# A change to a kernel

A Trainium2 kernel in raw Bass. Each change is traced through the code before it is run; then its result is given, and at the end why.

## The inputs

From the reference program:

~~~python
D_MODEL = 1024
BATCH = 1
SEQ = 512
DEPTH = 2
GLA_HEADS = 4
GLA_DK = 64
GLA_DV = 128
GLA_RANK = 16
GLA_TAU = 16.0
GLA_CHUNK = 64
DIFF_HEADS = 4
DIFF_DH = 64
DIFF_DV = 2 * DIFF_DH
Q_BLOCK = 128
REL_BUCKETS = 32
REL_MAX_DIST = 128
N_GROUPS = 4
EXPERTS_PER_GROUP = 8
N_EXPERTS = N_GROUPS * EXPERTS_PER_GROUP
TOP_K = 2
D_EXPERT = D_MODEL // 2
RMS_EPS = 1e-6
GLA_QK_W = GLA_HEADS * GLA_DK
GLA_V_W = GLA_HEADS * GLA_DV
DIFF_QK_W = DIFF_HEADS * 2 * DIFF_DH
DIFF_V_W = DIFF_HEADS * DIFF_DV
IN_SPLITS = (GLA_QK_W, GLA_QK_W, GLA_V_W, GLA_V_W, GLA_RANK, GLA_RANK,
             DIFF_QK_W, DIFF_QK_W, DIFF_V_W, D_MODEL, D_MODEL)
D_IN = GLA_QK_W * 2 + GLA_V_W * 2 + GLA_RANK * 2 + DIFF_QK_W * 2 + DIFF_V_W + D_MODEL * 2
HEAD_DIM = 64
D_MIX = D_MODEL
N_Q_HEADS = 8
N_KV_HEADS = 2
GQA_GROUP = N_Q_HEADS // N_KV_HEADS
ATTN_W = N_Q_HEADS * HEAD_DIM
KV_W = N_KV_HEADS * HEAD_DIM
N_SG_HEADS = 4
SG_W = N_SG_HEADS * HEAD_DIM
SG_CHUNK = 128
N_CONV_GROUPS = 4
def setup_inputs(seed=0):
    out = dict(first_inputs(seed))
    for name, value in second_inputs(seed + 1).items():
        if name != "x":
            out[name + "_2"] = value
    return out
def setup_inputs(seed=0):
    import zlib
    import numpy as np
    out = dict(_drawn_inputs(seed))
    spreads = {}
    factors = {'gla_b_up': 4.742,
     'gla_norm_g': 3.679,
     'diff_qnorm_g': 7.592,
     'diff_knorm_g': 8.0,
     'diff_lambda': 5.028,
     'diff_subnorm_g': 3.385,
     'b_router_group': 8.0,
     'b_router_expert': 5.876,
     'norm1_g_2': 3.873,
     'q_norm_g_2': 8.0,
     'k_norm_g_2': 8.0,
     'sg_norm_g_2': 8.0,
     'norm2_g_2': 5.01}
    for name, (base, spread) in spreads.items():
        noise = np.random.default_rng([zlib.crc32(name.encode()), seed]).standard_normal(out[name].shape)
        drawn = base * np.exp(spread * noise) if base else spread * noise
        out[name] = __import__('jax').numpy.asarray(drawn.astype(out[name].dtype))
    for name, factor in factors.items():
        out[name] = (out[name] * factor).astype(out[name].dtype)
    return out
~~~

## The kernel

This version passes the check below. Parts that the changes do not touch are left out, as marked.

~~~python
import math
from contextlib import ExitStack
import numpy as np
import concourse.bass as bass
from concourse import mybir
ALU = mybir.AluOpType
ACT = mybir.ActivationFunctionType
F32R = mybir.dt.float32r
F32 = mybir.dt.float32
I32 = mybir.dt.int32
AX_X = mybir.AxisListType.X
P = 128
D = 1024
KD = D // P
SEQ = 512
NT = SEQ // P
# ... lines 17 to 58 left out
    def __init__(self, sem, per, credit=0):
        self.sem, self.per, self.credit, self.given = sem, per, credit, 0
    def more(self, k=1):
        self.given += k
        return k
    def at(self, step, n):
        return step * self.per + (self.credit + n)
class Tickets:
    def __init__(self, order, done, freed):
        self.index = {name: n for n, (name, *_) in enumerate(order)}
        self.order, self.done, self.freed = order, done, freed
        count, last, self.nth, self.banks, self.priors = {}, {}, {}, {}, {}
        for n, (name, who, *bank) in enumerate(order):
            count[who] = count.get(who, 0) + 1
            self.nth[name] = count[who]
            self.banks[name] = bank[0] if bank else n % 8
            self.priors[name] = last.get(self.banks[name])
            last[self.banks[name]] = name
    def bank(self, name):
        return self.banks[name]
    def prior(self, name):
        return self.priors[name]
    def done_at(self, step, name):
        return self.done.at(step, self.index[name] + 1)
    def by(self, name):
        return self.freed[self.order[self.index[name]][1]]
    def freed_at(self, step, name):
        return self.by(name).at(step, self.nth[name])
def late_ada(i):
    return 4 + i // 2 if i % 2 == 0 and i < 16 else None
def branch(i):
    j, m = divmod(i - 2, 8)
# ... lines 91 to 95 left out
def order_a():
    t = [(("ada", 0), "V"), (("ada", 1), "V"), (("n1",), "V"), (("ada", 2), "V"), (("ada", 3), "V")] + [(("par",), "V"), (("adt", 0), "V"), (("nb",), "V"), (("lr",), "A"), (("gk", 0), "A")]
    t += [(("z", d, p), "V", bank) for (p, d), bank in zip(((0, 0), (0, 1), (1, 0), (1, 1)), (2, 3, 4, 7))]
    t += [(("gk", 1), "A"), (("gq", 0), "A", 5), (("gq", 1), "A")]
    t += [(("gv", i), "A") for i in range(4)]
    def kt(p):
        return [(("kt", p, d), "A") for d in range(2)]
    def kv(p):
        return [(("kv", p, d, j), "V") for d in range(2) for j in range(4)]
    def a(p):
        return [(("a", p, hh, tt), "V") for tt in range(2) for hh in range(2)]
    t += kt(0) + [(("gg", 0), "A")] + kv(0) + [(("gg", 1), "A")] + a(0) + [(("gg", 2), "A"), (("gg", 3), "A")]
    t += [(("o", 0, 0), "A"), (("o", 0, 1), "A")]
    t += kt(1) + [(("gn", 0), "A"), (("gn", 1), "A"), (("dq", 0), "A")] + kv(1) + [(("dq", 1), "A")] + a(1) + [(("dq", 2), "A"), (("dq", 3), "A")]
    t += [(("o", 1, 0), "A"), (("o", 1, 1), "A")]
    for tile, sums in KEYS_VALUES:
        t += [(tile, "A")] + [(name, "A") for name in sums]
    seq = [(h, q) for h in range(HEADS) for q in range(NT)]
    for i in range(len(seq) + 2):
        if i < len(seq):
            t += [(("L", i, c), "V") for c in range(2)]
        if i >= 2:
            beside = [(("T", i - 2), "A"), (branch(i), "A" if branch(i)[0] == "ga" else "V")]
            t += beside[::-1] if i == 2 else beside
            if i == LAST_STEP:
                t += [(("on", h), "A") for h in range(HEADS - 1)]
            if (i - 2) % NT == NT - 1:
                t += [(("pv", (i - 2) // NT), "A")]
        if late_ada(i):
            t += [(("ada", late_ada(i)), "V")]
        if i == LAST_STEP - 1:
            t += [(("adt", 1), "V")]
    t += [(("gb", 0), "A"), (("on", HEADS - 1), "A")]
    t += [(("gb", m), "A") for m in range(1, 8)] + [(("yb", m), "V") for m in range(8)]
    for m in range(KD):
        t += [(("wo", m), "V", m % 2)]
        if m == 0:
            t += [(("sh",), "V", 6)]
        if m == 5:
            t += [(("tm", i), "A", (2, 3, 4, 7)[i]) for i in range(4)]
    t += [(("n2",), "V", 6), (("rt",), "V", 5)]
    t += [(("tm", 4 + i), "A", i) for i in range(4)]
    t += [(("pos",), "V", 5)]
    t += [(("yt", i), "V", i) for i in range(8)]
    return t
def kv_chunks(j):
    return [k for k in range(NCH - 1) if 2 * (k // 4) + k % 2 == j]
def blocks_a():
    b = [(("ada", j), ("ada", j), s) for j, s in enumerate((3, 4, 5, 2))]
    b += [(("lr",), ("lr",), 0), (("gqk",), ("gq", 1), 1), (("gv",), ("gv", 3), 2), (("gg",), ("gg", 3), 0), (("dq",), ("dq", 3), 1),
          (("dk",), ("dk", 3), 2), (("dv",), ("dv", 3), 0), (("ga", 0), ("ga", 3), 1), (("ada", 4), ("ada", 4), 2), (("ya",), ("ya", 7), 0)]
    b += [(("ada", j), ("ada", j), 2) for j in (5, 6, 7)] + [(("ga", 1), ("ga", 7), 1)]
    b += [(("ada", j), ("ada", j), 2) for j in (8, 9, 10, 11)] + [(("gb", 0), ("gb", 3), 1)]
    b += [(("gb", 1), ("gb", 7), 2), (("yb",), ("yb", 7), 0), (("wo", 0), ("wo", 3), 1), (("wo", 1), ("wo", 7), 2), (("rt",), ("wo", 2), 0)]
    return [(name, last, s, None) for name, last, s in b]
FILL = {0: (("cc", 0), 0, 3), 1: (("cx", 0), 0, 3), 2: (("sv", 0), 0, 2), 3: (("sv", 0), 2, 3), 4: (("sv", 1), 0, 2), 5: (("sv", 1), 2, 3),
        6: (("cc", 1), 0, 2), 7: (("cc", 1), 2, 3), 8: (("cx", 1), 0, 2), 9: (("cx", 1), 2, 3), 10: (("cb", 0), 0, 2), 11: (("cb", 0), 2, 3),
        12: (("cb", 1), 0, 2), 13: (("cb", 1), 2, 3)}
BESIDE = {3: ("ws",), 7: ("svt", 0), 8: ("svt", 1), 12: ("mix", 0), 13: ("mix", 1)}
PAIRS = 4 * NT
MIX_ORDER = (0, 1, 4, 5, 6, 7, 2, 3)
MIX_SPLIT = {15: (0, 1), 16: (4, 5, 6, 7), 17: (2,), 18: (3,)}
AHEAD = 3
def filled(j):
    return [FILL[j][0]] if j in FILL and FILL[j][2] == 3 else []
def values_of(j):
    return (j - 6) // 4 if j >= 6 and j % 4 == 2 else None
def spread_of(j):
    return values_of(j - 1) if j - 1 < PAIRS + 2 else None
def order_b():
    t = [(("par", 0), "V"), (("par", 1), "V"), (("n1",), "V"), (("nb", 0), "V")]
    t += [(("kk",), "A"), (("su", 0), "A"), (("v",), "A"), (("ss", 0), "V"), (("sw", 0), "V"), (("su", 1), "A"), (("vt",), "A")]
    t += [(("q", 0), "A"), (("rk",), "V"), (("q", 1), "A"), (("ss", 1), "V"), (("sw", 1), "V"), (("q", 2), "A"), (("ss", 2), "V"), (("sw", 2), "V")]
    t += [(("q", 3), "A"), (("ss", 3), "V"), (("sw", 3), "V"), (("k", 0), "A"), (("k", 1), "A"), (("ss", 4), "V"), (("sw", 4), "V")]
# ... lines 170 to 182 stand in the diff
    for i in range(KF):
        t += [(("ug", i), "V"), (("uv", i), "V")]
    t += [(("dn", m), "V") for m in range(KD)]
    return t
UPS = [(2 * n, 2) for n in range(KF // 2 - 1)] + [(KF - 2, 1), (KF - 1, 1)]
def blocks_b():
    b = [(("in", 1), ("su", 1), 0), (("in", 0), ("q", 3), 1), (("in", 3), ("cx", 1), 2), (("in", 2), ("cb", 1), 0)]
    b += [(("wo", 0), ("wo", 3), 1), (("wo", 1), ("wo", 7), 2)]
    b += [(("up", n), ("uv", i + c - 1), n % 3) for n, (i, c) in enumerate(UPS)]
    b += [(("dn", m), ("dn", m), s) for m, s in enumerate((0, 1, 2, 0, 1, 2, 1, 2))]
    return [(name, last, s, None) for name, last, s in b]
SPLIT_A = [("lr",), ("gqk",), ("gv",), ("gg",), ("dq",), ("dk",), ("dv",), ("ga", 0), ("ga", 1), ("gb", 0), ("gb", 1), ("yb",), ("wo", 0),
           ("wo", 1)]
SPLIT_B = [name for name, *_ in blocks_b()]
TERMS = ((0, 0), (1, 0), (0, 1))
LATE_LOW = ((0, 0), (0, 1), (1, 0))
# ... lines 199 to 210 left out
        before = [last for _, last, s, _ in self.blocks[:n] if s == self.slot(name)]
# ... lines 212 to 221 left out
def program(nc, ctx, inp, out):
    def sb(name, shape, dt=F32):
        return ctx.enter_context(nc.sbuf_tensor("s_" + name, shape, dt))
    def sem(name):
        return ctx.enter_context(nc.semaphore(name))
    psum = ctx.enter_context(nc.psum_tensor("psum", [P, 8, 512], F32))
# ... lines 228 to 235 left out
    U = sb("units", [P, 32, 512])
# ... lines 237 to 239 left out
    T = sb("temps", [P, 4, 512])
    rank_high = nc.alloc_sbuf_tensor_at("s_rank_high", [P, 512], F32R, offset=at + 2048)
    aT = sb("aT", [P, 2, NT, P])
    ident = sb("ident", [P, P])
# ... lines 244 to 318 left out
    su, sv = U[:, 7:9], U[:, 9:11].rearrange("p a (t c) -> p (a t) c", c=256)
    cb, cc = U[:, 11:13], U[:, 13:15]
    cos_t, sin_t, sv_raw = U[:, 15], U[:, 16], U[:, 15:17]
    bp = U[:, 17:21]
    bwT = [U[:, 21:25], U[:, 25:29]]
    bsb = U[:, 29, 0:256].rearrange("p (i c) -> p i c", i=2)
    gvb = U[:, 29, 256:512]
    wsT = U[:, 30].rearrange("p (h c) -> p h c", h=4)
# ... lines 327 to 335 left out
    mix = [bq[:, i, :] for i in range(4)] + [su[:, i, :] for i in range(2)] + [cb[:, i, :] for i in range(2)]
# ... lines 337 to 353 left out
    TB = Tickets(tb, sig("b_tickets_done", len(tb), len(tb)),
                 {"V": sig("b_freed_by_vector", counts(tb, "V"), KD), "A": sig("b_freed_by_scalar", counts(tb, "A"))})
# ... lines 356 to 446 left out
    def tok(t, n=1):
        return slice(t * P, (t + n) * P)
    block = ctx.enter_context(nc.Block())
    @block.sync
    def _(sp):
# ... lines 452 to 470 left out
        def expert(l, number, e, u, layer_first, pieces=range(3)):
            for j in pieces:
                s = 3 * u + j
                if layer_first:
                    sp.wait_ge(TA.done.sem, TA.done_at(l, RA.reader_last(s) if s < 3 else last_of_high[s]))
# ... lines 476 to 482 left out
        with sp.Fori(0, DEPTH) as l:
            settle(sp)
            before = sp.value_load(cells[0:1, 0:1], min_val=0, max_val=BLOCKS)
            for name, *_ in RA.blocks:
# ... lines 487 to 492 left out
                else:
                    sp.wait_ge(TA.done.sem, TA.done_at(l, reader))
# ... lines 495 to 519 left out
        with sp.Fori(0, DEPTH) as l:
            for name, *_ in RB.blocks:
# ... lines 522 to 532 left out
                else:
                    sp.wait_ge(TB.done.sem, TB.done_at(l, reader))
# ... lines 535 to 551 left out
    def _(pool):
# ... lines 553 to 633 left out
        with pool.Fori(0, DEPTH) as l:
# ... lines 635 to 649 left out
            for h in range(HEADS):
                if h >= 2:
                    low_part(5 + h)
                if h < 2:
                    pool.wait_ge(TA.done.sem, TA.done_at(l, ("o", 1, 1)))
                else:
                    pool.wait_ge(TA.by(("L", NT * (h - 1) - 1, 1)).sem, TA.freed_at(l, ("L", NT * (h - 1) - 1, 1)))
# ... lines 657 to 660 left out
            pool.wait_ge(TA.done.sem, TA.done_at(l, ("L", HEADS * NT - 1, 1)))
# ... lines 662 to 696 left out
        for l in range(DEPTH):
# ... lines 698 to 713 left out
            pool.wait_ge(TB.freed["V"].sem, TB.freed["V"].at(l, 0))
# ... lines 715 to 723 left out
            for n in range(2, len(SPLIT_B)):
                low_part(n)
                if n == 2 and l < DEPTH - 1:
                    pool.wait_ge(TB.done.sem, TB.done_at(l, ("par", 1)))
# ... lines 728 to 730 left out
    def _(pe):
# ... lines 732 to 752 left out
        pe.transpose(psum[:, 2, 0:KD], prow[0:KD, 0, :], ident[0:KD, 0:KD]).then_inc(setup_p, 1)
# ... lines 754 to 760 left out
        with pe.Fori(0, DEPTH) as l:
            pe.wait_ge(TA.freed["V"].sem, l * TA.freed["V"].per + 1)
            def opened(name):
                prior = TA.prior(name)
                if prior:
                    pe.wait_ge(TA.by(prior).sem, TA.freed_at(l, prior))
                else:
                    pe.wait_ge(TA.freed["V"].sem, l * TA.freed["V"].per + max(TA.bank(name), 1))
                return psum[:, TA.bank(name), :]
            def done(last):
                last.then_inc(TA.done.sem, TA.done.more())
# ... lines 772 to 776 left out
            def block_parts(name):
                n = SPLIT_A.index(name)
                pe.wait_ge(weights_high_a.sem, weights_high_a.at(l, n + 1))
                pe.wait_ge(weights_low_a.sem, weights_low_a.at(l, n + 1))
                return slot_parts(4 + n % 2), slot_parts(RA.slot(name))
# ... lines 782 to 979 left out
                        pe.wait_ge(TA.by(("T", j)).sem, TA.freed_at(l, ("T", j)))
# ... lines 981 to 1010 left out
            def route(k):
                pe.wait_ge(TA.by(("wo", k)).sem, TA.freed_at(l, ("wo", k)))
# ... lines 1013 to 1124 left out
        with pe.Fori(0, DEPTH) as l:
            pe.wait_ge(TB.freed["V"].sem, TB.freed["V"].at(l, 0))
            def opened(name):
                prior = TB.prior(name)
                if prior:
                    pe.wait_ge(TB.by(prior).sem, TB.freed_at(l, prior))
                return psum[:, TB.bank(name), :]
            def done(last):
                last.then_inc(TB.done.sem, TB.done.more())
            def block_parts(name):
                n = SPLIT_B.index(name)
                pe.wait_ge(weights_high.sem, weights_high.at(l, n + 1))
                k = KF if name[0] == "dn" else KD
                return (*(parts[:, s, 0:size_b(name)].rearrange("p (k n) -> p k n", k=k) for s in (4 + n % 2, RB.slot(name))), n)
            def low_of_block(w):
                pe.wait_ge(weights_low.sem, weights_low.at(l, w[2] + 1))
            def term(o, w, c0, rhs, n, terms=LATE_LOW):
                a, b = terms[n]
                if a:
                    low_of_block(w)
                for k in range(len(rhs[b])):
                    last = mm(o, w[a][:, k, c0:c0 + P], rhs[b][k], n == 0 and k == 0, n == 2 and k == len(rhs[b]) - 1)
                return last
            h_rows = tuple([x[:, k, :] for k in range(KD)] for x in h_parts)
# ... lines 1149 to 1153 left out
            def first_tiles(names, w, cols, norm):
                outs = [opened(name) for name in names]
# ... lines 1156 to 1159 left out
                for o, c0 in zip(outs, cols):
                    term(o, w, c0, h_rows, 1, TERMS)
                pe.wait_ge(h_low_b.sem, h_low_b.at(l, KD * (norm + 1)))
                for o, c0 in zip(outs, cols):
                    done(term(o, w, c0, h_rows, 2, TERMS))
# ... lines 1165 to 1170 left out
            def spread(name, at, heads):
                o = opened(name)
                for t in range(NT):
                    for c in range(heads):
                        a, width = at + heads * t + c, P // heads
                        last = mm(o[width * c:width * c + width, tok(t)], few[:, a:a + 1].to_broadcast([P, width]), ident[:], True, True)
# ... lines 1177 to 1191 left out
            for c in range(2):
                o = opened(("par", c))
                done(pe.transpose(o[:, 0:NPB[c]], prow_b[c][0:NPB[c], :], ident[0:NPB[c], 0:NPB[c]]))
            token_sums(("n1",), squares_1[0], 0)
            pe.wait_ge(inverse_made.sem, inverse_made.at(l, 1))
            spread(("nb", 0), 8, 1)
            w = block_parts(("in", 1))
# ... lines 1199 to 1204 left out
            for t in range(NT):
                last = pe.transpose(o[:, tok(t)], v_raw[:, tok(t)], ident[:])
            done(last)
            w = block_parts(("in", 0))
# ... lines 1209 to 1215 left out
            for g in range(2):
                o = opened(("k", g))
                pe.wait_ge(TB.by(("rk",)).sem, TB.freed_at(l, ("rk",)))
                for hh in range(2):
                    last = mm(o[64 * hh:64 * hh + 64, :], ident[:, 64 * g:64 * g + 64], T[:, 3, :], True, True)
# ... lines 1221 to 1224 left out
            def weighted_values(i):
                o = opened(("pv", i))
                settle(pe)
                for c in range(2):
                    last_turned = ("T", NT * i + NT - 1, c)
                    pe.wait_ge(TB.by(last_turned).sem, TB.freed_at(l, last_turned))
                if i == 0:
                    pe.wait_ge(TB.by(("vt",)).sem, TB.freed_at(l, ("vt",)))
                for k in range(NT):
                    for c in range(2):
                        last = mm(o[64 * c:64 * c + 64, :], bv[:, k, 64 * (i // 2):64 * (i // 2) + 64], bwT[c][:, k, :], k == 0, k == NT - 1)
                done(last)
            def spread_inverse(i):
                pe.wait_ge(sums_inverted.sem, sums_inverted.at(l, i + 1))
                spread(("rb", i), 176 + 8 * (i % 2), 2)
            def output_part(o, w, m, places):
                for n in places:
                    k = MIX_ORDER[n]
                    if m == 0:
                        pe.wait_ge(mix_low.sem, mix_low.at(l, n + 1))
                    for x, (a, b) in enumerate(TERMS):
                        last = mm(o, w[a][:, k, P * m:P * m + P], mix_rows[b][k], n == 0 and x == 0, n == KD - 1 and x == 2)
                return last
            for j in range(PAIRS + 3):
                if j < PAIRS:
                    i, t = divmod(j, NT)
                    if t == 0:
                        pe.wait_ge(query_made.sem, query_made.at(l, i + 1))
                    if i % 2 == 0 and t == 0:
                        pe.wait_ge(TB.by(("k", i // 2)).sem, TB.freed_at(l, ("k", i // 2)))
                    banks = [opened(("L", j, c)) for c in range(2)]
# ... lines 1256 to 1261 stand in the diff
                    name, a, b = FILL[j]
                    w = block_parts(("in", 2 if name[0] in ("sv", "cb") else 3))
                    o = opened(name) if a == 0 else psum[:, TB.bank(name), :]
                    for n in range(a, b):
                        last = term(o, w, (256 if name[0] in ("cx", "cb") else 0) + P * name[1], h_rows, n)
                    if b == 3:
                        done(last)
                if j == PAIRS + 2:
                    w = block_parts(("wo", 0))
                    low_of_block(w)
                    outs = []
# ... lines 1273 to 1287 stand in the diff
                    if kind == "ws":
                        pe.wait_ge(tables_in.sem, tables_in.at(l, 6 * 16))
                        for h in range(4):
                            last = pe.transpose(o[:, tok(h)], wsr[:, h, :], ident[:])
                    elif kind == "svt":
                        x = BESIDE[j][1]
                        pe.wait_ge(TB.by(("sv", 1)).sem, TB.freed_at(l, ("sv", 1)))
                        for y in range(2):
                            for f in range(2):
                                last = pe.transpose(o[:, 256 * y + P * f:256 * y + P * f + P], sv_raw[:, f, tok(2 * x + y)], ident[:])
                    else:
                        i = BESIDE[j][1]
                        pe.wait_ge(sv_normed.sem, sv_normed.at(l, NT))
                        pe.wait_ge(TB.by(("ws",)).sem, TB.freed_at(l, ("ws",)))
                        for t in range(NT):
                            for c in range(2):
                                h = 2 * i + c
                                last = mm(o[64 * c:64 * c + 64, tok(t)], sv[:, t, 64 * h:64 * h + 64], wsT[:, h, :], True, True)
                    done(last)
            spread_inverse(3)
            outs.append(opened(("wo", AHEAD - 1)))
            output_part(outs[AHEAD - 1], w, AHEAD - 1, range(6))
            for m in range(AHEAD):
                done(output_part(outs[m], w, m, (6, 7)))
            for m in range(AHEAD, KD):
                if m == 4:
                    w = block_parts(("wo", 1))
                fm_parts(("wo", m), w, P * (m % 4), mix_rows)
            token_sums(("n2",), squares_2[0], 1)
            pe.wait_ge(inverse_made.sem, inverse_made.at(l, 3))
            spread(("nb", 1), 8, 1)
            for n, (i, many) in enumerate(UPS):
                w = block_parts(("up", n))
# ... lines 1321 to 1328 left out
            for m in range(KD):
                w = block_parts(("dn", m))
                if m == 0:
                    o = opened(("dn", 0))
                    low_of_block(w)
# ... lines 1334 to 1340 left out
        pe.wait_ge(TB.freed["V"].sem, DEPTH * TB.freed["V"].per + KD)
        for j in range(8):
            for f in range(4):
                last = pe.transpose(psum[:, j, tok(f)], xT[:, 4 * (j % 2) + f, tok(j // 2)], ident[:])
            last.then_inc(out_turned, 1)
    @block.vector
    def _(ve):
        for s in (m_take_written, m_put_written, m_act_made, m_actT_copied, y_summed):
            ve.sem_inc(s.sem, s.credit)
        for j in range(8):
            ve.wait_ge(setup_p, 1 + j)
            ve.tensor_copy(xT[:, 4 * (j % 2):4 * (j % 2) + 4, tok(j // 2)],
                           psum[:, j, :].rearrange("p (f s) -> p f s", f=4)).then_inc(setup_v, 1)
        ve.wait_ge(setup_d, 48)
        ve.tensor_copy(U[0:BUCKETS, 3, :].rearrange("p (h m) -> p h m", h=HEADS),
                       U[0:BUCKETS, 2, 0:HEADS].rearrange("p (h c) -> p h c", c=1).to_broadcast([BUCKETS, HEADS, P])).then_inc(setup_v, 1)
# ... lines 1357 to 1361 left out
        ve.memset(sc[:, 39:40], 0.0).then_inc(TA.freed["V"].sem, 2 * NT - 1)
        with ve.Fori(0, DEPTH) as l:
# ... lines 1364 to 1367 left out
            def done(name):
                ve.wait_ge(TA.done.sem, TA.done_at(l, name))
                return psum[:, TA.bank(name), :]
# ... lines 1371 to 1405 left out
            for k in range(KD):
# ... lines 1407 to 1409 left out
                else:
                    ins.then_inc(TA.by(("nb",)).sem, TA.by(("nb",)).more())
# ... lines 1412 to 1450 left out
            def end_keys(p):
                for d in range(2):
                    ve.wait_ge(keys_queries_decayed.sem, keys_queries_decayed.at(l, 4 * p + 2 * d + 1))
                    if p:
                        ve.wait_ge(TA.done.sem, TA.done_at(l, ("kt", 0, d)))
                    n3 = kinv[:, d, p, :].rearrange("p (n c) -> p n c", c=CH)
                    ve.tensor_tensor(kend[:, d, :].rearrange("p (n c) -> p n c", c=CH), n3,
                                               dec[:, 2 * p + d, :].rearrange("p (n c) -> p n c", c=1).to_broadcast([P, NCH, CH]), ALU.mult).then_inc(end_keys_made.sem, end_keys_made.more())
            def states(p):
                if p:
                    ve.wait_ge(TA.done.sem, TA.done_at(l, ("o", 0, 1)))
# ... lines 1462 to 1475 left out
            def mask_scores(p):
                for tt in range(2):
                    for hh in range(2):
                        if p and tt == 0:
                            ve.wait_ge(TA.done.sem, TA.done_at(l, ("o", 0, hh)))
# ... lines 1481 to 1492 left out
            ve.wait_ge(TA.done.sem, TA.done_at(l, ("gv", 0)))
# ... lines 1494 to 1517 left out
            for i in range(HEADS * NT + 2):
                if i < HEADS * NT:
                    h, t = divmod(i, NT)
                    b = i % 2
                    if i >= 2:
                        ve.wait_ge(TA.done.sem, TA.done_at(l, ("T", i - 2)))
                    if t == 0:
                        ve.wait_ge(relm_in[h].sem, relm_in[h].at(l, 16))
                    for c in range(2):
                        o = done(("L", i, c))
                        settle(ve)
                        ve.tensor_tensor_reduce(pe_[:, b, c, :], o, relm[h % 2][:, 384 - P * t:896 - P * t], 1.0, -3.0e38,
                                                                      ALU.add, ALU.max, sc[:, 8 + 2 * b + c:9 + 2 * b + c]).then_inc(TA.by(("L", i, c)).sem, TA.by(("L", i, c)).more())
                    ve.wait_ge(TA.by(("L", i, 1)).sem, TA.freed_at(l, ("L", i, 1)))
# ... lines 1532 to 1565 left out
            ve.tensor_tensor(router, wview(RA, ("rt",), KD, 36), s1[:, 8:16].rearrange("p (k c) -> p k c", c=1).to_broadcast([P, KD, 36]), ALU.mult).then_inc(router_scaled.sem, router_scaled.more())
# ... lines 1567 to 1576 left out
            for m in range(KD):
                ve.scalar_tensor_tensor(out=xT[:, m, :], in0=done(("wo", m)), scalar=mod[:, 16 + m:17 + m], in1=xT[:, m, :], op0=ALU.mult, op1=ALU.add).then_inc(TA.by(("wo", m)).sem, TA.by(("wo", m)).more())
# ... lines 1579 to 1583 left out
            ve.tensor_scalar(stat[:, 0:4], done(("n2",))[:, 0:4], 1.0 / D, EPS, ALU.mult, ALU.add).then_inc(TA.by(("n2",)).sem, TA.by(("n2",)).more())
# ... lines 1585 to 1634 left out
            def pick_slots(number, e, u):
                if u >= 2:
                    ve.wait_ge(m_index_made.sem, m_index_made.at(number, u - 1))
                ve.tensor_tensor(pick[u % 2], posm[:, :, bass.ds(e, 1)].to_broadcast([P, NT, P]), iota0[:, None, :].to_broadcast([P, NT, P]), ALU.is_equal).then_inc(m_picked.sem, m_picked.more())
            def write_take(number, pairs, u):
# ... lines 1640 to 1642 left out
                ve.tensor_scalar(take_at[:, u % 2, :], psum[:, 7, 0:1], 2.0, half_row[:, 0:1], ALU.mult, ALU.add).then_inc(m_take_written.sem, m_take_written.more())
            def write_put(number, pairs, u):
                ve.wait_ge(m_index_made.sem, m_index_made.at(number, u + 1))
                ve.wait_ge(m_scattered[u % 2], pairs * 16 + (16 * (u // 2) + 32))
                ve.tensor_scalar(put_at[:, u % 2, :], psum[:, 7, 1:2], 2.0, half_row[:, 0:1], ALU.mult, ALU.add).then_inc(m_put_written.sem, m_put_written.more())
                ve.tensor_copy(gsl[:, u % 2:u % 2 + 1], psum[:, 7, 2:3]).then_inc(m_put_written.sem, m_put_written.more())
# ... lines 1649 to 1669 left out
            ve.tensor_tensor(spread, thr[:, None, 0:7].to_broadcast([P, NEXP, 7]),
                             o[:, P:P + NEXP].rearrange("p (e c) -> p e c", c=1).to_broadcast([P, NEXP, 7]), ALU.is_lt).then_inc(TA.by(("pos",)).sem, TA.by(("pos",)).more())
# ... lines 1672 to 1687 left out
            def multiply(number, u):
                ve.wait_ge(m_silu_made.sem, m_silu_made.at(number, u + 1))
                ve.wait_ge(m_act_turned.sem, m_act_turned.at(number, u - 1))
                ve.tensor_tensor(act[u], sil[u], psum[:, u, 256:512], ALU.mult).then_inc(m_act_made.sem, m_act_made.more())
            def turned_act(number, u):
                ve.wait_ge(m_act_turned.sem, m_act_turned.at(number, u + 1))
                ve.wait_ge(m_down_made.sem, m_down_made.at(number, u - 1))
                ve.tensor_copy(actT[u][:, :, :], psum[:, 4, 0:256].rearrange("p (k s) -> p k s", k=2)).then_inc(m_actT_copied.sem, m_actT_copied.more())
# ... lines 1696 to 1754 left out
        ve.wait_ge(TA.freed["V"].sem, DEPTH * TA.freed["V"].per + (2 * NT - 1))
        ve.memset(sc[:, 39:40], 0.0).then_inc(TB.freed["V"].sem, KD)
        links = [0]
        for l in range(DEPTH):
            linkB.given = 0
            for s in (TB.freed["V"], inverse_made, h_made_b, h_low_b, query_made, sv_mean, max_negated_b, sums_inverted, gated, convolved,
# ... lines 1761 to 1765 left out
            def done(name):
                ve.wait_ge(TB.done.sem, TB.done_at(l, name))
                return psum[:, TB.bank(name), :]
            def norm(which, sums, gain):
                name = ("nb", which)
# ... lines 1771 to 1822 left out
            def divide(i):
                o = done(("rb", i))
                ve.wait_ge(TB.by(("pv", i)).sem, TB.freed_at(l, ("pv", i)))
                ve.tensor_tensor(bq[:, i, :], bq[:, i, :], o, ALU.mult).then_inc(TB.by(("rb", i)).sem, TB.by(("rb", i)).more())
            for j in range(PAIRS + 3):
                if j < PAIRS:
                    i, t = divmod(j, NT)
                    b = 2 * (j % 2)
                    ve.wait_ge(TB.done.sem, TB.done_at(l, ("L", j, 1)))
                    link(ve.tensor_reduce(few[:, 152 + b:154 + b], psum[:, b:b + 2, :], AX_X, ALU.max))
                    r = 120 + 8 * i + 2 * t
                    ve.scalar_tensor_tensor(out=few[:, 156 + b:158 + b], in0=few[:, 152 + b:154 + b], scalar=-1.0, in1=few[:, r:r + 2],
                                            op0=ALU.mult, op1=ALU.mult).then_inc(max_negated_b.sem, max_negated_b.more())
                if j >= 4 and j % NT == 0:
                    i = j // NT - 1
# ... lines 1838 to 1843 stand in the diff
                    if name[0] == "cx":
                        x = name[1]
# ... lines 1846 to 1857 stand in the diff
                    o = done(name)
                    ve.tensor_tensor(T[:, 2 + x, :].rearrange("p (t s) -> p t s", t=NT), o.rearrange("p (t s) -> p t s", t=NT),
                                     bsb[:, x:x + 1, :].to_broadcast([P, NT, P]), ALU.add).then_inc(TB.by(name).sem, TB.by(name).more())
                    ve.wait_ge(TB.by(name).sem, TB.freed_at(l, name))
                    ve.wait_ge(TB.by(("su", x)).sem, TB.freed_at(l, ("su", x)))
                    ve.tensor_tensor(su[:, x, :], T[:, 2 + x, :], su[:, x, :], ALU.mult).then_inc(gated.sem, gated.more())
                if j == PAIRS + 2:
                    divide(3)
                if j == 9:
                    ve.wait_ge(sv_squared.sem, sv_squared.at(l, NT))
                    ve.tensor_scalar(few[:, 16:20], few[:, 12:16], 1.0 / 256, EPS, ALU.mult, ALU.add).then_inc(sv_mean.sem, sv_mean.more())
                if j == 10:
                    ve.wait_ge(root_taken_b.sem, root_taken_b.at(l, 7))
                    link(ve.reciprocal(few[:, 24:28], few[:, 20:24]))
                    for t in range(NT):
                        ve.scalar_tensor_tensor(out=sv[:, t, :], in0=sv[:, t, :], scalar=few[:, 24 + t:25 + t], in1=gvb, op0=ALU.mult, op1=ALU.mult).then_inc(sv_normed.sem, sv_normed.more())
                if j in (4, 11):
                    x = int(j == 11)
                    w = [par[:, PB["cw"] + 2 * tap + x:PB["cw"] + 2 * tap + x + 1] for tap in range(3)]
                    ve.wait_ge(TB.by(("cx", x)).sem, TB.freed_at(l, ("cx", x)))
                    link(ve.tensor_scalar(T[:, x, :], cc[:, x, :], w[1], None, ALU.mult))
                    link(ve.scalar_tensor_tensor(out=T[:, x, 1:SEQ], in0=cc[:, x, 0:SEQ - 1], scalar=w[0], in1=T[:, x, 1:SEQ], op0=ALU.mult, op1=ALU.add))
                    link(ve.scalar_tensor_tensor(out=T[:, x, 0:SEQ - 1], in0=cc[:, x, 1:SEQ], scalar=w[2], in1=T[:, x, 0:SEQ - 1], op0=ALU.mult, op1=ALU.add))
                if j == 15:
                    for x in range(2):
                        ve.wait_ge(TB.by(("cb", x)).sem, TB.freed_at(l, ("cb", x)))
                        ve.tensor_tensor(cb[:, x, :], T[:, x, :], cb[:, x, :], ALU.mult).then_inc(convolved.sem, convolved.more())
                for k in MIX_SPLIT.get(j, ()):
                    ve.wait_ge(mix_high.sem, mix_high.at(l, MIX_ORDER.index(k) + 1))
                    ve.tensor_tensor(h_low[:, k, :], mix[k], h_hi[:, k, :].bitcast(F32), ALU.subtract).then_inc(mix_low.sem, mix_low.more())
            for m in range(KD):
                ve.tensor_tensor(xT[:, m, :], done(("wo", m)), xT[:, m, :], ALU.add).then_inc(TB.by(("wo", m)).sem, TB.by(("wo", m)).more())
# ... lines 1890 to 1892 left out
            norm(1, ("n2",), PB["n2"])
# ... lines 1894 to 1918 left out
        for j in range(8):
            ve.wait_ge(out_turned, j + 1)
            ve.tensor_copy(flat(hT[:, 2 * (j // 2):2 * (j // 2) + 2])[:, 512 * (j % 2):512 * (j % 2) + 512], psum[:, j, :]).then_inc(out_copied, 1)
    @block.scalar
    def _(ae):
        def copy(o, i, scale=None):
            return ae.activation(o, i, ACT.Copy) if scale is None else ae.activation(o, i, ACT.Copy, scale=scale)
# ... lines 1926 to 1928 left out
        ae.activation(cact[:, :, 32], psum[:, 2, 0:KD], ACT.Silu).then_inc(setup_a, 1)
        for h in range(HEADS):
            ae.wait_ge(setup_p, 10 + h)
            copy(U[:, 8 + 2 * h:10 + 2 * h], psum[:, 2 * h:2 * h + 2, :]).then_inc(setup_a, 1)
        with ae.Fori(0, DEPTH) as l:
            settle(ae)
            before = ae.value_load(cells[0:1, 0:1], min_val=0, max_val=BLOCKS)
            def done(name):
                ae.wait_ge(TA.done.sem, TA.done_at(l, name))
                return psum[:, TA.bank(name), :]
# ... lines 1939 to 1942 left out
            def square_head(name, raw, copied=None):
# ... lines 1944 to 1946 left out
                if 2 <= k < 12:
                    ae.wait_ge(TA.done.sem, TA.done_at(l, NORMS[k - 2]))
# ... lines 1949 to 1955 left out
            def high_part(n):
# ... lines 1957 to 1959 left out
                if n:
                    last = {name: last for name, last, *_ in RA.blocks}[SPLIT_A[n - 2]] if n >= 3 else ("ada", 3 - n)
                    ae.wait_ge(TA.done.sem, TA.done_at(l, last))
                copy(high_of(n)[:, 0:size], ring[:, s, 0:size]).then_inc(weights_high_a.sem, weights_high_a.more())
            for t in range(NT):
                ae.wait_ge(TA.freed["V"].sem, l * TA.freed["V"].per + (2 * t + 1))
# ... lines 1966 to 1970 left out
            for k in range(KD):
                if k < KD - 1:
                    ae.wait_ge(h_scaled.sem, h_scaled.at(l, k + 1))
                else:
                    ae.wait_ge(TA.by(("nb",)).sem, TA.freed_at(l, ("nb",)))
# ... lines 1976 to 2002 left out
            def copy_kt(p):
                for d in range(2):
                    o = done(("kt", p, d))
                    if p:
                        ae.wait_ge(TA.done.sem, TA.done_at(l, ("kv", 0, d, 3)))
# ... lines 2008 to 2046 left out
            for i in range(HEADS * NT + 2):
# ... lines 2048 to 2053 left out
                if i == LAST_STEP - 1:
                    ae.wait_ge(TA.by(("L", 11, 1)).sem, TA.freed_at(l, ("L", 11, 1)))
                    for head in range(HEADS - 1):
                        square_head(("on", head), dq[:, head, :], ("pv", head))
                if i >= 2:
                    j = i - 2
                    def copy_turned():
                        o = done(("T", j))
                        if j >= NT:
                            ae.wait_ge(TA.done.sem, TA.done_at(l, ("pv", j // NT - 1)))
                        copy(wT[:, :, tok(j % NT)], o.rearrange("p (k s) -> p k s", k=NT)).then_inc(TA.by(("T", j)).sem, TA.by(("T", j)).more())
# ... lines 2065 to 2071 left out
                    if i == LAST_STEP:
                        ae.wait_ge(TA.by(("L", 15, 1)).sem, TA.freed_at(l, ("L", 15, 1)))
                        for head in range(HEADS - 1):
                            take_root(("on", head))
                    if j % NT == NT - 1:
                        copy(dq[:, j // NT, :], done(("pv", j // NT))).then_inc(TA.by(("pv", j // NT)).sem, TA.by(("pv", j // NT)).more())
# ... lines 2078 to 2104 left out
            squares(KD, lambda k: ae.wait_ge(TA.by(("wo", k)).sem, TA.freed_at(l, ("wo", k))), U)
            ae.wait_ge(TA.by(("n2",)).sem, TA.freed_at(l, ("n2",)))
# ... lines 2107 to 2126 left out
            def silu(number, u):
                ae.wait_ge(m_in_read[1].sem, m_in_read[1].at(number, u + 1))
                ae.wait_ge(m_act_made.sem, m_act_made.at(number, u - 1))
                ae.activation(sil[u], psum[:, u, 0:256], ACT.Silu).then_inc(m_silu_made.sem, m_silu_made.more())
            def scale_y(number, pairs, u):
# ... lines 2132 to 2134 left out
                ae.activation(ys[u], psum[:, 5 + u, :], ACT.Copy, scale=gsl[:, u:u + 1]).then_inc(m_ys_made.sem, m_ys_made.more())
# ... lines 2136 to 2155 left out
        with ae.Fori(0, DEPTH) as l:
            def done(name):
                ae.wait_ge(TB.done.sem, TB.done_at(l, name))
                return psum[:, TB.bank(name), :]
# ... lines 2160 to 2166 left out
            def high_part(n):
# ... lines 2168 to 2170 left out
                if n >= 2:
                    ae.wait_ge(TB.done.sem, TB.done_at(l, last))
# ... lines 2173 to 2175 left out
            def h_high_part(which):
                for k in range(KD):
                    if k < KD - 1:
                        ae.wait_ge(h_made_b.sem, h_made_b.at(l, (KD - 1) * which + k + 1))
                    else:
                        ae.wait_ge(TB.by(("nb", which)).sem, TB.freed_at(l, ("nb", which)))
                    copy(h_hi[:, k, :], hT[:, k, :]).then_inc(h_high_b.sem, h_high_b.more())
            def take(name, place, scale=None):
                copy(place, done(name), scale).then_inc(TB.by(name).sem, TB.by(name).more())
            def take_head(x):
                name = ("kk",) if x == 0 else ("q", x - 1)
                o = done(name)
                if x >= 2:
                    ae.wait_ge(TB.done.sem, TB.done_at(l, ("ss", x - 2)))
                ae.activation(T[:, x % 2, :], o, ACT.Square).then_inc(head_squared_b.sem, head_squared_b.more())
                if x == 0:
                    take(name, T[:, 3, :], par[:, PB["kn"]:PB["kn"] + 1])
                else:
                    take(name, bq[:, x - 1, :], sc[:, 7:8])
# ... lines 2195 to 2197 left out
            squares(squares_1, lambda k: ae.wait_ge(TB.freed["V"].sem, TB.freed["V"].at(l, k + 1 - KD)))
# ... lines 2199 to 2202 left out
            take(("su", 0), su[:, 0, :])
            take(("v",), v_raw)
            head_root(0)
            take(("su", 1), su[:, 1, :])
            take(("vt",), bv[:, :, :].rearrange("p t c -> p (t c)"))
# ... lines 2208 to 2214 left out
            for g in range(2):
                take(("k", g), bk[:, g, :])
            head_root(3)
            head_root(4)
            high_part(3)
            for j in range(PAIRS + 3):
                if j < PAIRS:
                    i, t = divmod(j, NT)
                    b = 2 * (j % 2)
                    ae.wait_ge(max_negated_b.sem, max_negated_b.at(l, j + 1))
                    for c in range(2):
                        if j >= 2:
                            ae.wait_ge(TB.done.sem, TB.done_at(l, ("T", j - 2, c)))
                        r = 120 + 8 * i + 2 * t + c
# ... lines 2229 to 2237 stand in the diff
                    i, t = divmod(j - 2, NT)
                    o = done(("T", j - 2, 0))
# ... lines 2240 to 2245 stand in the diff
                    x = BESIDE[j][1]
                    take(BESIDE[j], U[:, 9 + x, :])
                    ae.wait_ge(TB.by(BESIDE[j]).sem, TB.freed_at(l, BESIDE[j]))
                    for t in (2 * x, 2 * x + 1):
                        ae.activation(v_raw[:, 256 * (t % 2):256 * (t % 2) + 256], sv[:, t, :], ACT.Square, accum_out=few[:, 12 + t:13 + t]).then_inc(sv_squared.sem, sv_squared.more())
                if j == 9:
                    ae.wait_ge(sv_mean.sem, sv_mean.at(l, 1))
                    ae.activation(few[:, 20:24], few[:, 16:20], ACT.Sqrt).then_inc(root_taken_b.sem, root_taken_b.more())
                if j == 10:
                    high_part(4)
                if j == PAIRS + 1:
                    high_part(5)
                for k in MIX_SPLIT.get(j, ()):
                    if k == 0:
                        ae.wait_ge(TB.done.sem, TB.done_at(l, ("cb", 1)))
                    if k < 4:
                        ae.wait_ge(TB.by(("rb", k)).sem, TB.freed_at(l, ("rb", k)))
# ... lines 2263 to 2266 left out
                    copy(h_hi[:, k, :], mix[k]).then_inc(mix_high.sem, mix_high.more())
            def wo_added(k):
                if k == 4:
                    high_part(6)
                ae.wait_ge(TB.by(("wo", k)).sem, TB.freed_at(l, ("wo", k)))
            squares(squares_2, wo_added)
            take_root(("n2",), 4, (0, 4))
# ... lines 2274 to 2299 left out
    for s, who in ((linkA, "A"), (linkB, "B")):
# ... lines 2301 to 2328 left out
~~~

## The check

Each version is built for the chip and then run in the instruction-level simulator with its race detector on. The run must end, and the outputs must be finite and agree with the reference within bounds. A version can fail by a data race, a semaphore race, a deadlock, NaN or inf, wrong values, a read of memory that it has not written, or a refusal by the build. The simulator fills memory that was never written with NaN and refuses most reads of bytes that still belong to an earlier tile.

## Change 1, to the kernel above

~~~diff
--- before.py
+++ after.py
@@ -170,13 +170,13 @@
     for j in range(PAIRS + 3):
         if j < PAIRS:
             t += [(("L", j, c), "A", 2 * (j % 2) + c) for c in range(2)]
-        if spread_of(j) is not None:
-            t += [(("rb", spread_of(j)), "V", 6)]
-        t += [(name, "V" if name[0] == "cx" else "A", 7) for name in filled(j)]
         if values_of(j) is not None:
             t += [(("pv", values_of(j)), "A", 6)]
         if 2 <= j < PAIRS + 2:
             t += [(("T", j - 2, 0), "A", 4), (("T", j - 2, 1), "V", 5)]
+        if spread_of(j) is not None:
+            t += [(("rb", spread_of(j)), "V", 6)]
+        t += [(name, "V" if name[0] == "cx" else "A", 7) for name in filled(j)]
         if j in BESIDE:
             t += [(BESIDE[j], "V" if BESIDE[j][0] == "mix" else "A", 6)]
     t += [(("rb", 3), "V", 7)] + [(("wo", m), "V", m % 6) for m in range(KD)] + [(("n2",), "V"), (("nb", 1), "V")]
@@ -1256,6 +1256,15 @@
                     for c in range(2):
                         rows = slice(64 * c, 64 * c + 64)
                         done(mm(banks[c], bq[rows, i, tok(t)], bk[rows, i // 2, :], True, True))
+                if values_of(j) is not None and j < PAIRS + 2:
+                    weighted_values(values_of(j))
+                if 2 <= j < PAIRS + 2:
+                    for c in range(2):
+                        o = opened(("T", j - 2, c))
+                        pe.wait_ge(TB.by(("L", j - 2, c)).sem, TB.freed_at(l, ("L", j - 2, c)))
+                        for k in range(NT):
+                            last = pe.transpose(o[:, tok(k)], bp[:, 2 * (j % 2) + c, tok(k)], ident[:])
+                        done(last)
                 if spread_of(j) is not None:
                     spread_inverse(spread_of(j))
                 if j in FILL:
@@ -1273,15 +1282,8 @@
                     for m in range(AHEAD - 1):
                         outs.append(opened(("wo", m)))
                         output_part(outs[m], w, m, range(6))
-                if values_of(j) is not None:
+                if j == PAIRS + 2:
                     weighted_values(values_of(j))
-                if 2 <= j < PAIRS + 2:
-                    for c in range(2):
-                        o = opened(("T", j - 2, c))
-                        pe.wait_ge(TB.by(("L", j - 2, c)).sem, TB.freed_at(l, ("L", j - 2, c)))
-                        for k in range(NT):
-                            last = pe.transpose(o[:, tok(k)], bp[:, 2 * (j % 2) + c, tok(k)], ident[:])
-                        done(last)
                 if j in BESIDE:
                     kind = BESIDE[j][0]
                     o = opened(BESIDE[j])
@@ -1838,6 +1840,12 @@
                     a = 8 * (i % 2)
                     ve.wait_ge(TB.by(("L", j - 1, 1)).sem, TB.freed_at(l, ("L", j - 1, 1)))
                     ve.reciprocal(few[:, 176 + a:184 + a], few[:, 160 + a:168 + a]).then_inc(sums_inverted.sem, sums_inverted.more())
+                if 2 <= j < PAIRS + 2:
+                    i, t = divmod(j - 2, NT)
+                    o = done(("T", j - 2, 1))
+                    if i and t == 0:
+                        ve.wait_ge(TB.done.sem, TB.done_at(l, ("pv", i - 1)))
+                    ve.tensor_copy(bwT[1][:, :, tok(t)], o.rearrange("p (k s) -> p k s", k=NT)).then_inc(TB.by(("T", j - 2, 1)).sem, TB.by(("T", j - 2, 1)).more())
                 if spread_of(j) is not None:
                     divide(spread_of(j))
                 for name in filled(j):
@@ -1846,12 +1854,6 @@
                         o = done(name)
                         ve.wait_ge(TB.by(("cc", x)).sem, TB.freed_at(l, ("cc", x)))
                         ve.tensor_tensor(cc[:, x, :], cc[:, x, :], o, ALU.mult).then_inc(TB.by(name).sem, TB.by(name).more())
-                if 2 <= j < PAIRS + 2:
-                    i, t = divmod(j - 2, NT)
-                    o = done(("T", j - 2, 1))
-                    if i and t == 0:
-                        ve.wait_ge(TB.done.sem, TB.done_at(l, ("pv", i - 1)))
-                    ve.tensor_copy(bwT[1][:, :, tok(t)], o.rearrange("p (k s) -> p k s", k=NT)).then_inc(TB.by(("T", j - 2, 1)).sem, TB.by(("T", j - 2, 1)).more())
                 if j in BESIDE and BESIDE[j][0] == "mix":
                     x = BESIDE[j][1]
                     name = ("mix", x)
@@ -2229,9 +2231,6 @@
                         s = 160 + 8 * (i % 2) + 2 * t + c
                         ae.activation(bp[:, b + c, :], psum[:, b + c, :], ACT.Exp, bias=few[:, 156 + b + c:157 + b + c], scale=few[:, r:r + 1],
                                       accum_out=few[:, s:s + 1]).then_inc(TB.by(("L", j, c)).sem, TB.by(("L", j, c)).more())
-                for name in filled(j):
-                    if name[0] != "cx":
-                        take(name, {"cc": cc, "cb": cb, "sv": sv_raw}[name[0]][:, name[1], :])
                 if values_of(j) is not None:
                     take(("pv", values_of(j)), bq[:, values_of(j), :])
                 if 2 <= j < PAIRS + 2:
@@ -2240,6 +2239,9 @@
                     if i and t == 0:
                         ae.wait_ge(TB.done.sem, TB.done_at(l, ("pv", i - 1)))
                     copy(bwT[0][:, :, tok(t)], o.rearrange("p (k s) -> p k s", k=NT)).then_inc(TB.by(("T", j - 2, 0)).sem, TB.by(("T", j - 2, 0)).more())
+                for name in filled(j):
+                    if name[0] != "cx":
+                        take(name, {"cc": cc, "cb": cb, "sv": sv_raw}[name[0]][:, name[1], :])
                 if j in BESIDE and BESIDE[j][0] == "ws":
                     take(("ws",), wsT.rearrange("p h c -> p (h c)"))
                 if j in BESIDE and BESIDE[j][0] == "svt":
~~~

### Trace

1. Hunks in order.
- `order_b`: per trip, from L, rb, filled, pv, T, BESIDE to L, pv, T, rb, filled, BESIDE. Banks stay explicit: L 0-3, T 4/5, pv/rb/BESIDE 6, filled 7.
- PE, first part: `weighted_values` (for j < 18) and the T transposes move ahead of `spread_inverse` and FILL.
- PE, second part: the old places go; only j = 18 keeps `weighted_values` after the wo parts.
- Vector: the copy into `bwT[1]` moves ahead of `divide` and the cx multiply.
- Scalar: the cc/cb/sv `take` moves behind the pv take and the `bwT[0]` copy.

2. Does the TB.done count still match PE issue order? `done_at` is the list index plus one. At j=0 PE signals L, L, cc0. At j=6: L, L, pv0, T(4,0), T(4,1); the FILL part (0,2) signals nothing. At j=7: L, L, T(5,0), T(5,1), rb0, cc1, svt0. The list gives the same sequences. At j=18 the list holds only pv3, then rb3. PE opens wo0 and wo1 without `done`, then signals pv3, and `spread_inverse(3)` signals rb3. The counts agree.

3. Do the freed counts match? A tickets at j=7: L, L, T(5,0), cc1, svt0; Scalar does exps, copy, take cc1, take svt0. At j=6: L, L, pv0, T(4,0), the same in code. V tickets at j=7: T(5,1), rb0; Vector copies, then divides. At j=9: T(7,1), cx1, matched. At j=12, T(10,1) then mix0, matched. The last trips, 17 and 18, give T(15) and pv3. The nth values hold.

4. Do banks or priors shift? Default banks use `n % 8`, but every moved ticket names its bank and the list length is unchanged, so n2 and nb keep their index. Bank 6 has pv at 6, 10, 14, 18, rb at 7, 11, 15 and BESIDE at 3, 7, 8, 12, 13; pv and rb never share a trip, and rb precedes BESIDE at 7 as before. Banks 7, 4 and 5 keep their chains.

5. Could PE now stall for ever in the earlier T? At j it needs T(j-3,c) freed, which comes from trip j-1 of Scalar and Vector, and L(j-2,c) freed, from Scalar trip j-2. Scalar's exp at j waits for T(j-2,c) done, which PE signals in trip j after only those older events. Scalar trip j-1 also contains its filled take, but that follows the T copy, and T's free needs only the copy. No cycle there.

6. Does pv0 come too early? At j=6 it waits for both T(3,c) frees, made in trip 5. Scalar and Vector copy T(4) at j=6 only after `done_at(l, ("pv", i - 1))`, here pv0. PE issues pv0 before T(4), so `bwT` is read before it is overwritten and neither wait blocks. pv1 and pv2 at 10 and 14 repeat this; pv3 at 18 needs T(15), copied at 17.

7. rb0 at j=7 waits for `sums_inverted` 1, from Vector trip 4, and for bank 6's pv0 free, from Scalar trip 6. `divide(0)` waits for rb0 done and pv0 freed. svt0 then waits for the divide. Vector reaches it after T(5,1), which PE has already signalled. rb1 and rb2 use reciprocals of trips 8 and 12.

8. FILL dependencies: cx0 at PE j=1 needs cc0 freed by Scalar j=0. sv0 at j=2 needs cx0 freed by Vector j=1. cx1 opens at j=8 after cc1, freed by Scalar j=7, where T(5,0) ahead of it is available. cb0 opens at 10 after cx1, Vector trip 9. A group split over two trips keeps bank 7 to itself, so T and pv do not clear its bits: the Trainium skill's PSUM page limits the `first_mm` clearing to the output's own bank and quadrants.

9. Do later waits lose cover? Vector's cc product waits for cc's free; convolution at 4 and 11 waits for cx; svt waits for sv1. `h_hi` rewriting at 15 waits for cb1 done, the last FILL, still issued at 13. `high_part(4)` at 10 and `high_part(5)` at 17 follow readers cx1 and cb1, at 9 and 13. Scalar's sv_mean wait at 9 needs Vector trip 9, which needs T(7,1) and cx1, neither dependent on later Scalar work. The bodies of `high_part` and the low parts are partly left out; the printed waits of `high_part` use ticket names.

10. Operands and engines of the moved instructions are unchanged. The riskiest move is the `bwT` copies against the earlier pv, closed by the `("pv", i - 1)` wait together with PE issuing pv first. All three engines and the ticket list move consistently, so the forecast is that the check is passed.

Verdict before the run: it passes the check (chance of passing: 95 in 100).

### Result

The version passed the check. It also gave the right result on a Trainium2 chip.

## Why change 1 passed

A near version deadlocked:

~~~text
DeadlockException: Deadlock detected!
simulate(): machine quiescent with 15 timeline(s) still parked — deadlock:
  Core 0: ACT waits for PE, PE waits for ACT.
  The program has branches, so an instruction said to be still to come may never run.
  Core 0: ACT is stuck at I-13702 (Activation, kernel.py:2233): b_tickets_done (
~~~

From that version to this one (the hunks that bear on the fault; 3 others are left out):

~~~diff
--- before.py
+++ after.py
@@ -172,14 +171,14 @@
         if j < PAIRS:
             t += [(("L", j, c), "A", 2 * (j % 2) + c) for c in range(2)]
-        if j in BESIDE:
-            t += [(BESIDE[j], "V" if BESIDE[j][0] == "mix" else "A", 4)]
-        t += [(name, "V" if name[0] == "cx" else "A", FILL_BANK[name]) for name in filled(j)]
+        if values_of(j) is not None:
+            t += [(("pv", values_of(j)), "A", 6)]
+        if 2 <= j < PAIRS + 2:
+            t += [(("T", j - 2, 0), "A", 4), (("T", j - 2, 1), "V", 5)]
         if spread_of(j) is not None:
             t += [(("rb", spread_of(j)), "V", 6)]
-        if values_of(j) is not None:
-            t += [(("pv", values_of(j)), "A", 6 + values_of(j) // 2)]
-        if 2 <= j < PAIRS + 2:
-            t += [(("T", j - 2, 0), "A", 4), (("T", j - 2, 1), "V", 5)]
-    t += [(("rb", 3), "V", 6)] + [(("wo", m), "V", m % 6) for m in range(KD)] + [(("n2",), "V"), (("nb", 1), "V")]
+        t += [(name, "V" if name[0] == "cx" else "A", 7) for name in filled(j)]
+        if j in BESIDE:
+            t += [(BESIDE[j], "V" if BESIDE[j][0] == "mix" else "A", 6)]
+    t += [(("rb", 3), "V", 7)] + [(("wo", m), "V", m % 6) for m in range(KD)] + [(("n2",), "V"), (("nb", 1), "V")]
     for i in range(KF):
         t += [(("ug", i), "V"), (("uv", i), "V")]
@@ -1258,4 +1257,32 @@
                         rows = slice(64 * c, 64 * c + 64)
                         done(mm(banks[c], bq[rows, i, tok(t)], bk[rows, i // 2, :], True, True))
+                if values_of(j) is not None and j < PAIRS + 2:
+                    weighted_values(values_of(j))
+                if 2 <= j < PAIRS + 2:
+                    for c in range(2):
+                        o = opened(("T", j - 2, c))
+                        pe.wait_ge(TB.by(("L", j - 2, c)).sem, TB.freed_at(l, ("L", j - 2, c)))
+                        for k in range(NT):
+                            last = pe.transpose(o[:, tok(k)], bp[:, 2 * (j % 2) + c, tok(k)], ident[:])
+                        done(last)
+                if spread_of(j) is not None:
+                    spread_inverse(spread_of(j))
+                if j in FILL:
+                    name, a, b = FILL[j]
+                    w = block_parts(("in", 2 if name[0] in ("sv", "cb") else 3))
+                    o = opened(name) if a == 0 else psum[:, TB.bank(name), :]
+                    for n in range(a, b):
+                        last = term(o, w, (256 if name[0] in ("cx", "cb") else 0) + P * name[1], h_rows, n)
+                    if b == 3:
+                        done(last)
+                if j == PAIRS + 2:
+                    w = block_parts(("wo", 0))
+                    low_of_block(w)
+                    outs = []
+                    for m in range(AHEAD - 1):
+                        outs.append(opened(("wo", m)))
+                        output_part(outs[m], w, m, range(6))
+                if j == PAIRS + 2:
+                    weighted_values(values_of(j))
                 if j in BESIDE:
                     kind = BESIDE[j][0]
@@ -1280,30 +1307,4 @@
                                 last = mm(o[64 * c:64 * c + 64, tok(t)], sv[:, t, 64 * h:64 * h + 64], wsT[:, h, :], True, True)
                     done(last)
-                if j in FILL:
-                    name, a, b = FILL[j]
-                    w = block_parts(("in", 2 if name[0] in ("sv", "cb") else 3))
-                    o = opened(name) if a == 0 else psum[:, TB.bank(name), :]
-                    for n in range(a, b):
-                        last = term(o, w, (256 if name[0] in ("cx", "cb") else 0) + P * name[1], h_rows, n)
-                    if b == 3:
-                        done(last)
-                if spread_of(j) is not None:
-                    spread_inverse(spread_of(j))
-                if j == PAIRS + 2:
-                    w = block_parts(("wo", 0))
-                    low_of_block(w)
-                    outs = []
-                    for m in range(AHEAD - 1):
-                        outs.append(opened(("wo", m)))
-                        output_part(outs[m], w, m, range(6))
-                if values_of(j) is not None:
-                    weighted_values(values_of(j))
-                if 2 <= j < PAIRS + 2:
-                    for c in range(2):
-                        o = opened(("T", j - 2, c))
-                        pe.wait_ge(TB.by(("L", j - 2, c)).sem, TB.freed_at(l, ("L", j - 2, c)))
-                        for k in range(NT):
-                            last = pe.transpose(o[:, tok(k)], bp[:, 2 * (j % 2) + c, tok(k)], ident[:])
-                        done(last)
             spread_inverse(3)
             outs.append(opened(("wo", AHEAD - 1)))
@@ -2233,11 +2232,4 @@
                         ae.activation(bp[:, b + c, :], psum[:, b + c, :], ACT.Exp, bias=few[:, 156 + b + c:157 + b + c], scale=few[:, r:r + 1],
                                       accum_out=few[:, s:s + 1]).then_inc(TB.by(("L", j, c)).sem, TB.by(("L", j, c)).more())
-                if j in BESIDE and BESIDE[j][0] == "ws":
-                    take(("ws",), wsT.rearrange("p h c -> p (h c)"))
-                if j in BESIDE and BESIDE[j][0] == "svt":
-                    take(BESIDE[j], U[:, 9 + BESIDE[j][1], :])
-                for name in filled(j):
-                    if name[0] != "cx":
-                        take(name, {"cc": cc, "cb": cb, "sv": sv_raw}[name[0]][:, name[1], :])
                 if values_of(j) is not None:
                     take(("pv", values_of(j)), bq[:, values_of(j), :])
@@ -2248,6 +2240,12 @@
                         ae.wait_ge(TB.done.sem, TB.done_at(l, ("pv", i - 1)))
                     copy(bwT[0][:, :, tok(t)], o.rearrange("p (k s) -> p k s", k=NT)).then_inc(TB.by(("T", j - 2, 0)).sem, TB.by(("T", j - 2, 0)).more())
+                for name in filled(j):
+                    if name[0] != "cx":
+                        take(name, {"cc": cc, "cb": cb, "sv": sv_raw}[name[0]][:, name[1], :])
+                if j in BESIDE and BESIDE[j][0] == "ws":
+                    take(("ws",), wsT.rearrange("p h c -> p (h c)"))
                 if j in BESIDE and BESIDE[j][0] == "svt":
                     x = BESIDE[j][1]
+                    take(BESIDE[j], U[:, 9 + x, :])
                     ae.wait_ge(TB.by(BESIDE[j]).sem, TB.freed_at(l, BESIDE[j]))
                     for t in (2 * x, 2 * x + 1):
~~~

The riskiest point is Scalar's `Exp` at trip j. It waits for T(j-2,c), which PE signals in the same trip. Nothing PE needs before that signal may depend on Scalar work that follows the `Exp`.

In this version `opened(("T", j - 2, c))` waits for bank 4 or 5's prior holder, T(j-3,c), copied in trip j-1. pv goes first but uses bank 6; rb, filled and BESIDE follow T. Explicit banks keep T alone in 4 and 5, and `order_b`, PE, Scalar and Vector agree on the new order.

The near version put `BESIDE[j]` in bank 4 ahead of T. At j=3, T(1,0) therefore had ws as prior, so PE waited for `take(("ws",), ...)`. Scalar reaches that take only after `Exp` 3, which waits for T(1,0) done. The message shows this shape: ACT waits for PE on `b_tickets_done` at an Activation, and PE waits for ACT. It does not name PE's wait, so j=3 is likely; svt0 at j=7 would close the same cycle (not run). The rule comes from the code: a bank's next opener waits for its prior's free. The original kernel had BESIDE in bank 6, after T.

The trace in hindsight. Step 5 decided it by putting the T transposes against Scalar's `Exp`; step 4 supplied the bank chains.

Step 5 is too narrow in "after only those older events". At trips 6, 10 and 14 PE first runs pv, which also waits for bank 6's priors ws, svt1 and mix1, freed in trips 3, 8 and 13. At t = 0 it also waits for `query_made`. The waits checkable in print are older than Scalar's `Exp` j, so the conclusion stands.

The other recounted ticket orders, banks and trips hold. Step 9 rested partly on left-out bodies of `high_part` and the low parts; the pass settles that doubt for the simulator, and the stated chip run gave the right result.

To carry over. When tickets sharing PSUM banks are reordered, check for each opener that its bank's prior holder is freed by work that does not come after a wait on the opener's own result.
